# A change to a kernel

A Trainium2 kernel in Tile. Each change is traced through the code before it is run; then its result is given, and at the end why.

## The inputs

From the reference program:

~~~python
D_MODEL = 1024
BATCH = 1
SEQ = 256
DEPTH = 2
GRID_W = 64
CTX_LEN = 256
N_EVEN = (DEPTH + 1) // 2
N_ODD = DEPTH // 2
HEAD_DIM = 64
ATTN_HEADS = (D_MODEL // 2) // HEAD_DIM
ATTN_KV_HEADS = ATTN_HEADS // 4
ATTN_GROUP = ATTN_HEADS // ATTN_KV_HEADS
WINDOW = 128
ATTN_BLOCK = 128
ROPE_BASE = 10000.0
HGRN_EXPAND = 128
HGRN_WIDTH = D_MODEL // 2
HGRN_HEADS = HGRN_WIDTH // HGRN_EXPAND
HGRN_DK = HGRN_EXPAND
HGRN_DV = HGRN_EXPAND
CHUNK = 64
RET_HEADS = 4
RET_DK = D_MODEL // RET_HEADS
RET_DV = 2 * RET_DK
RET_BASE = 10000.0
FFN_HIDDEN = -(-8 * D_MODEL // (3 * 256)) * 256
A_Q = ATTN_HEADS * HEAD_DIM
A_KV = ATTN_KV_HEADS * HEAD_DIM
EVEN_PARTS = (('a_q', A_Q), ('a_k', A_KV), ('a_v', A_KV), ('b_q', HGRN_WIDTH), ('b_ff', HGRN_WIDTH),
              ('b_fb', HGRN_WIDTH), ('b_i', HGRN_WIDTH), ('b_g', HGRN_WIDTH))
EVEN_IN = A_Q + 2 * A_KV + 5 * HGRN_WIDTH
EVEN_OUT = A_Q + HGRN_HEADS * HGRN_DV
ODD_OUT = RET_HEADS * RET_DV
EPS = 1e-6
DN_HEADS = 8
def setup_inputs(seed=0):
    out = dict(first_inputs(seed))
    for name, value in second_inputs(seed + 1).items():
        if name != "x":
            out[name + "_2"] = value
    return out
def setup_inputs(seed=0):
    import zlib
    import numpy as np
    out = dict(_drawn_inputs(seed))
    spreads = {}
    factors = {'norm_g': 4.031,
     'attn_qk_norm_g': 8.0,
     'attn_sink': 8.0,
     'hgrn_out_norm_g': 8.0,
     'hgrn_lb': 8.0,
     'norm_mix_2': 4.818,
     'dn_norm_2': 7.643,
     'swa_q_norm_2': 8.0,
     'swa_k_norm_2': 8.0,
     'swa_sinks_2': 3.885,
     'norm_ffn_2': 3.041,
     'ffn_conv_b_2': 5.245}
    for name, (base, spread) in spreads.items():
        noise = np.random.default_rng([zlib.crc32(name.encode()), seed]).standard_normal(out[name].shape)
        drawn = base * np.exp(spread * noise) if base else spread * noise
        out[name] = jnp.asarray(drawn.astype(out[name].dtype))
    for name, factor in factors.items():
        out[name] = (out[name] * factor).astype(out[name].dtype)
    return out
~~~

## The kernel

This version passes the check below. Parts that the changes do not touch are left out, as marked.

~~~python
from contextlib import ExitStack, contextmanager
import numpy as np
import concourse.bass as bass
import concourse.tile as tile
from concourse import mybir
from concourse.ap import AP
from concourse._compat import with_exitstack
F32 = mybir.dt.float32
F32R = mybir.dt.float32r
I32 = mybir.dt.int32
AF = mybir.ActivationFunctionType
ALU = mybir.AluOpType
AX = mybir.AxisListType
PSUM = bass.MemoryType.PSUM
P = 128
D = 1024
NEG = -1.0e30
EPS = 1e-6
FFH = 2816
NFB = FFH // P
def _consts():
    c = {}
# ... lines 23 to 38 left out
    c["rmask"] = f(np.tile((np.arange(512) % 64 != 0)[None], (P, 1)))
# ... lines 40 to 43 left out
    for tb in range(2):
# ... lines 45 to 48 left out
    c["pinv"] = np.tile(pinv[None], (P, 1))
    groups = {"even": [k for k in c if k in ("rmask",) or k[:4] in ("acos", "asin")],
              "lev": [k for k in c if k.startswith("lev")]}
    groups["main"] = [k for k in c if not any(k in g for g in groups.values())]
    cols, arrs = {}, {}
    for g, names in groups.items():
        off = 0
        for k in names:
            cols[k] = (off, off + c[k].shape[1])
            off += c[k].shape[1]
        arrs[g] = np.ascontiguousarray(np.concatenate([c[k] for k in names], 1).astype(np.float32))
# ... lines 60 to 77 left out
_COLS, _ARRS = _consts()
def _rev(ap):
    dims = [list(d) for d in ap.ap]
    s, n = dims[-1]
    dims[-1] = [-s, n]
    return AP(ap.tensor, ap.offset + s * (n - 1), dims)
class Net:
    def __init__(self, ctx, tc, I, out):
        self.ctx, self.tc, self.nc, self.I, self.out = ctx, tc, tc.nc, I, out
        self.n = 0
        e = ctx.enter_context
        self.cp = e(tc.tile_pool(name="cp", bufs=1, reuse_waits="tile"))
        self.wp = e(tc.tile_pool(name="wp", bufs=2))
        self.st = e(tc.tile_pool(name="st", bufs=4))
        self.mpool = e(tc.tile_pool(name="mp", bufs=1, reuse_waits="tile"))
        self.gran, self.pool_every = 0, 4
    def t(self, pool, shape, dtype=F32, tag=None, bufs=None):
        self.n += 1
        kw = {} if bufs is None else {"bufs": bufs}
        return pool.tile(list(shape), dtype, tag=tag or f"u{self.n}", name=f"{tag or 'u'}_{self.n}", **kw)
    @contextmanager
    def psum(self, **banks):
        assert sum(banks.values()) == 8
        self.n += 1
        self.banks = banks
        with self.tc.tile_pool(name=f"ps{self.n}", bufs=1, space=PSUM, reuse_waits="tile") as self.ps:
            for tag in ("acc", "mod", "rc", "sm"):
                if tag in banks:
                    self.bank(tag)
            yield
    def bank(self, tag):
        if tag not in self.banks:
            tag = "acc" if tag == "mod" else "sm"
        return self.t(self.ps, [P, 512], tag=tag, bufs=self.banks[tag])
    def acc(self):
        return self.bank("acc")
    def sm(self):
        return self.bank("sm")
    def rc(self):
        return self.bank("rc")
    def sw(self):
        return self.bank("mod")
    def col(self, w=1, tag="col"):
        return self.t(self.st, [P, w], tag=f"{tag}{w}", bufs=8 if w == 1 else 3)
    def const(self, pool, group):
        a = _ARRS[group]
        ct = self.t(pool, a.shape, I32 if a.dtype == np.int32 else F32, tag=f"k_{group}", bufs=1)
        self.nc.sync.dma_start(ct, self.I[f"k_{group}"])
        return ct
    def c(self, name, group=None):
        a, b = _COLS[name]
        return (self.cmain if group is None else group)[:, a:b]
    def rsqrt(self, ss, w, scale):
        v = self.col(w, "rv")
        self.nc.gpsimd.tensor_scalar(v, ss, scale, EPS, ALU.mult, ALU.add)
        r = self.col(w, "rr")
        self.nc.gpsimd.tensor_tensor(r, v, self.neghalf[:, 0:w], ALU.pow)
        return r
    def split(self, hi, lo, src, lo_eng=None):
        self.nc.scalar.copy(hi, src)
        (lo_eng or self.nc.vector).tensor_tensor(lo, src, hi.bitcast(F32), ALU.subtract)
# ... lines 139 to 141 left out
        raw = v(self.t(self.wp, [P, 1024], tag="raw", bufs=4))
# ... lines 143 to 151 left out
    def mm3(self, out, ah, al, bh, bl, start, stop):
        mm = self.nc.tensor.matmul
        mm(out, lhsT=ah, rhs=bh, start=start, stop=False)
        mm(out, lhsT=ah, rhs=bl, start=False, stop=False)
        mm(out, lhsT=al, rhs=bh, start=False, stop=stop)
    def proj_tm(self, h, tbs, w, c0, cw, evac, rows=None, kbs=None, tail=0):
        kbs = list(range(w.shape[0] // P)) if kbs is None else list(kbs)
        per = min(len(kbs), 1024 // cw)
        outer = tail * per >= len(kbs)
        accs = {} if outer else {tb: self.acc() for tb in tbs}
        k0s = list(range(0, len(kbs), per))
        def load(k0):
            ks = kbs[k0:k0 + per]
            if rows is not None:
                srcs = rows(ks, c0, cw)
            else:
                s = w[ks[0] * P:(ks[-1] + 1) * P, c0:c0 + cw].rearrange("(k p) n -> p k n", p=P)
                srcs = [(0, P, 0, len(ks), s)]
            wh, wl = self.wload(srcs, len(ks), cw)
            return [(k, wh[:, j, :], wl[:, j, :]) for j, k in enumerate(ks)]
        def mul(tb, n, k, wh, wl):
            hh, hl = h(k)
            s = slice(n * P, n * P + P)
            self.mm3(accs[tb][:, :cw], hh[:, s], hl[:, s], wh, wl, k == kbs[0], k == kbs[-1])
        cut = len(k0s) - tail
        for k0 in k0s[:cut]:
            for kw in load(k0):
                for n, tb in enumerate(tbs):
                    mul(tb, n, *kw)
        last = [kw for k0 in k0s[cut:] for kw in load(k0)]
        for n, tb in enumerate(tbs):
            if outer:
                accs[tb] = self.acc()
            for kw in last:
                mul(tb, n, *kw)
            evac(tb, accs[tb][:, :cw])
    def proj_narrow(self, h, tbs, w, c0, cw, evac):
        for o in range(0, cw, 256):
            self.proj_tm(h, tbs, w, c0 + o, 256, lambda tb, pa, s=slice(o, o + 256): evac(tb, s, pa), tail=2)
    def wfm(self, w, c0):
        g = []
        for k0 in (0, 4):
            s = w[k0 * P:(k0 + 4) * P, c0:c0 + 256].rearrange("(k p) n -> p k n", p=P)
            g.append(self.wload([(0, P, 0, 4, s)], 4, 256))
        return lambda k: (g[k // 4][0][:, k % 4], g[k // 4][1][:, k % 4])
    def fm_block(self, h, t0, t1, wt, fb, out):
        s = slice(fb * P, fb * P + P)
        mm = self.nc.tensor.matmul
        for k in range(8):
            wh, wl = wt(k)
            hh, hl = h(k)
            mm(out, lhsT=wh[:, s], rhs=hh[:, t0:t1], start=k == 0, stop=False)
            mm(out, lhsT=wh[:, s], rhs=hl[:, t0:t1], start=False, stop=False)
            mm(out, lhsT=wl[:, s], rhs=hh[:, t0:t1], start=False, stop=k == 7)
    def fm_pair(self, h, T, w, c0):
        wt = self.wfm(w, c0)
        for f0 in range(0, 2, 512 // T):
            pa = self.acc().rearrange("p (f t) -> p f t", t=T)
            for f in range(512 // T):
                self.fm_block(h, 0, T, wt, f0 + f, pa[:, f])
            yield slice(f0, f0 + 512 // T), pa
    def setup(self):
        nc, I = self.nc, self.I
        self.cmain = self.const(self.cp, "main")
        self.ident = self.c("ident")
        self.neghalf = self.t(self.cp, [P, 40], tag="neghalf")
        nc.gpsimd.memset(self.neghalf, -0.5)
        self.half = self.t(self.cp, [P, 16], tag="half")
        nc.gpsimd.memset(self.half, 0.5)
        self.ones2 = self.t(self.cp, [P, 2], tag="ones2")
        nc.gpsimd.memset(self.ones2, 1.0)
        rows = self.t(self.wp, [P, 1024], tag="raw", bufs=4)[:96, :P]
        r8 = lambda a: a.rearrange("(k p) -> k p", p=P)
        self.vidx = {}
        at = 0
        def put(key, ap):
            nonlocal at
            n = ap.shape[0]
            nc.sync.dma_start(rows[at:at + n], ap)
            self.vidx[key] = at
            at += n
        put("c", I["c"].rearrange("o (k p) -> (o k) p", p=P))
        put("cc", r8(I["c_ctx"]))
        put("c2", I["c_2"].rearrange("o (k p) -> (o k) p", p=P))
        put("ng", I["norm_g"].rearrange("l s (k p) -> (l s k) p", p=P))
        put("nm", I["norm_mix_2"].rearrange("l (k p) -> (l k) p", p=P))
        put("nf", I["norm_ffn_2"].rearrange("l (k p) -> (l k) p", p=P))
        put("lb", I["hgrn_lb"].rearrange("l (k p) -> (l k) p", p=P))
        pt = self.sm()
        nc.tensor.transpose(pt[:, :at], rows[:at], self.ident[:at, :at])
        self.vc = self.t(self.cp, [P, 96], tag="vcols")
        nc.vector.tensor_copy(self.vc[:, :at], pt[:, :at])
        self.ones = self.t(self.cp, [P, 32], tag="ones")
        nc.gpsimd.memset(self.ones, 1.0)
        sil = self.sil = self.t(self.cp, [P, 24], tag="sil")
        nc.scalar.activation(sil, self.vc[:, 0:24], AF.Silu)
        self.cond = []
        for keys in ((0, 8), (16,)):
            s = self.t(self.cp, [P, 8, 32], tag=f"cond{len(self.cond)}")
            nc.gpsimd.memset(s, 0.0)
            for m, o in enumerate(keys):
                nc.vector.tensor_copy(s[:, :, m], sil[:, o:o + 8])
            self.cond.append(s)
    def vcol(self, key, i, n=8):
        a = self.vidx[key] + i * n
        return self.vc[:, a:a + n]
    def mods(self, w, bias, cond, nm):
        self.n += 1
        cols = self.t(self.mpool, [P, 2, 48], tag="modcols", bufs=4)
        dram = self.tc.dram_tile([nm, 6 * D], F32, name=f"moddram{self.n}")
        return {"w": w, "bias": bias, "cond": cond, "nm": nm, "cols": cols, "dram": dram}
    def mod_round(self, M, r, big=False):
        nc = self.nc
        w, cond = M["w"], M["cond"]
        pa = self.bank("mod")
        gw = 2 if big else 1
        for k in range(8):
            for g in range(0, 4, gw):
                raw = self.t(self.wp, [P, 1024], tag="raw", bufs=4) if big else self.t(self.mpool, [P, 512], tag="mraw", bufs=3)
                c0 = r * 2048 + g * 512
                nc.sync.dma_start(raw, w[k * P:k * P + P, c0:c0 + gw * 512])
                for q in range(gw):
                    nc.tensor.matmul(pa[32 * (g + q):32 * (g + q) + 32], lhsT=cond[:, k, :], rhs=raw[:, q * 512:q * 512 + 512],
                                     start=k == 0, stop=k == 7)
        self.mod_cols(M, r, pa, range(M["nm"]))
    def mod_sums(self, M, r, pool, v):
        nc = self.nc
        pa = self.bank("mod")
        for g in range(4):
            acc = self.t(pool, [P, 512], tag="macc", bufs=2)
            for k in range(8):
                raw = self.t(self.mpool, [P, 512], tag="mraw", bufs=3)
                c0 = r * 2048 + g * 512
                nc.sync.dma_start(raw, M["w"][k * P:k * P + P, c0:c0 + 512])
                if k:
                    nc.vector.scalar_tensor_tensor(acc, raw, v[:, k:k + 1], acc, ALU.mult, ALU.add)
                else:
                    nc.scalar.activation(acc, raw, AF.Copy, scale=v[:, 0:1])
            nc.tensor.matmul(pa[32 * g:32 * g + 32], lhsT=self.ones, rhs=acc, start=True, stop=True)
        self.mod_cols(M, r, pa, range(1))
    def mod_cols(self, M, r, pa, ms):
        nc = self.nc
        bias, cols, dram = M["bias"], M["cols"], M["dram"]
        row = self.t(self.mpool, [P, 512], tag="modrow", bufs=1)
        nc.gpsimd.memset(row, 0.0)
        for m in ms:
            src = bias[r * 2048:r * 2048 + 2048].rearrange("(g n) -> g n", n=512)
            nc.sync.dma_start(self.quads(row, m), src)
        nc.vector.tensor_tensor(row, pa, row, ALU.add)
        if r > 0:
            for m in ms:
                nc.sync.dma_start(dram[m, r * 2048:r * 2048 + 2048].rearrange("(g n) -> g n", n=512), self.quads(row, m))
        pt = self.bank("mod")
        for j in range(4):
            nc.tensor.transpose(pt[:, j * P:j * P + P], row[:, j * P:j * P + P], self.ident)
        v = pt.rearrange("p (j g q) -> p g j q", j=4, q=32)
        for m in ms:
            nc.vector.tensor_copy(cols[:, m, r * 16:r * 16 + 16].rearrange("p (g j) -> p g j", g=4), v[:, :, :, m])
    def quads(self, row, m):
        return row.rearrange("(g q) n -> g q n", q=32)[:, m]
    def modpair(self, cols, m, shift, scale, gain):
        a = self.t(self.mpool, [P, 8], tag="moda", bufs=4)
        self.nc.vector.scalar_tensor_tensor(a, cols[:, m, scale * 8:scale * 8 + 8], 1.0, gain, ALU.add, ALU.mult)
        return a, cols[:, m, shift * 8:shift * 8 + 8]
    def gate(self, pool, dram, m, sec, bufs=1):
        gt = self.t(pool, [P, D], tag="gate", bufs=bufs)
        self.nc.sync.dma_start(gt, dram[m, sec * D:sec * D + D].unsqueeze(0).to_broadcast([P, D]))
        return gt
    def square(self, x, pool, bufs=2):
        junk = self.t(pool, [P, x.shape[-1]], tag="xs", bufs=bufs)
        ss = self.col()
        self.nc.scalar.activation(junk, x, AF.Square, scale=float(D ** -0.5), accum_out=ss)
        return ss
    def norm_fm_rows(self, x, pool, bank="sm", part=EPS):
        nc = self.nc
        if isinstance(x, tuple):
            src, x = x[0], self.t(pool, [P, D], tag="xin", bufs=4)
            nc.sync.dma_start(x, src)
        ss = self.square(x if part is EPS else x[:, 512:], pool)
        rs = self.col(1, "rs")
        nc.gpsimd.tensor_scalar(ss, ss, part, None, ALU.add)
        nc.gpsimd.tensor_tensor(rs, ss, self.neghalf[:, 0:1], ALU.pow)
        diag = self.t(pool, [P, P], tag="diag", bufs=2)
        nc.vector.tensor_scalar(diag, self.ident, rs, None, ALU.mult)
        pts = []
        for half in range(2):
            pt = self.bank(bank)
            for j in range(4):
                k = half * 4 + j
                nc.tensor.matmul(pt[:, j * P:j * P + P], lhsT=x[:, k * P:k * P + P], rhs=diag, start=True, stop=True)
            pts.append(pt)
        return pts
    def norm_fm_cols(self, pts, ab, h, t0, pool):
        nc = self.nc
        a, b = ab
        hh, hl = h
        for half, pt in enumerate(pts):
            hf = self.t(pool, [P, 4, P], tag="hf", bufs=2)
            for j in range(4):
                k = half * 4 + j
                if j % 2:
                    nc.scalar.activation(hf[:, j], pt[:, j * P:j * P + P], AF.Identity, bias=b[:, k:k + 1], scale=a[:, k:k + 1])
                else:
                    nc.vector.tensor_scalar(hf[:, j], pt[:, j * P:j * P + P], a[:, k:k + 1], b[:, k:k + 1], ALU.mult, ALU.add)
# ... lines 356 to 359 left out
        def make(c0, last=False):
            def evac(tb, pa):
                w = pa.shape[-1]
                tmp = self.t(pool, [P, 512], tag="res", bufs=2)[:, :w]
                g = gt[tb // 2 * 2]
                nc.vector.tensor_tensor(tmp, pa, g[:, c0:c0 + w], ALU.mult)
                xc = x[tb][:, c0:c0 + w]
                (nc.vector if last and c0 else nc.gpsimd).tensor_tensor(xc, xc, tmp, ALU.add)
                if last:
                    (self.norm if c0 else self.norm_half)(tb)
            return evac
        return make
    def out_proj(self, h, tbs, w, x, gt, pool, rows=None, kbs=None):
        ev = self.residual(x, gt, pool)
        for c0 in (0, 512):
            self.proj_tm(h, tbs, w, c0, 512, ev(c0, True), rows=rows, kbs=kbs, tail=c0 // 128)
    def fm_tiles(self):
        hi, lo = self.hT
        return (hi, lo), lambda k: (hi[:, k], lo[:, k])
    def open_h(self, pool, T):
        self.T = T
        self.hT = tuple(self.t(pool, [P, 8, T], F32R, tag=nm) for nm in ("hTh", "hTl"))
    def scratch(self, x, ab):
        self.n += 1
        self.nx, self.nab, self.nss = x, ab(), {}
        self.ns = ExitStack()
        self.npool = self.ns.enter_context(self.tc.tile_pool(name=f"nm{self.n}", bufs=1, side="right", reuse_waits="tile"))
    def ffn(self, h, tbs, w_in, w_out, x, gt, follow, conv=None):
        nc, tc = self.nc, self.tc
        T = len(tbs) * P
        if follow:
            self.scratch(*follow)
        with tc.tile_pool(name=f"ff{self.n}", bufs=1, reuse_waits="tile") as pool:
            nb = 6 if T == 512 else 11
            gt = gt(pool)
            groups = [range(0, 6), range(6, 11)] if T == 512 else [range(0, 11)]
            for js in groups:
                hid = {}
                for j in js:
                    hi = self.t(pool, [P, 2, T], F32R, tag="hidh", bufs=nb)
                    lo = self.t(pool, [P, 2, T], F32R, tag="hidl", bufs=nb)
                    hid[j] = (hi, lo)
                    act = self.t(pool, [P, 2, T], tag="act", bufs=2)
                    c = (w_in, j * 256, FFH + j * 256)
                    for part, f, t, pa in self.first_pair(h, tbs, *c, pool, conv) if j == 0 else self.pairs(h, T, *c):
                        a = act[:, f, t]
                        if part == 1:
                            nc.vector.tensor_tensor(a, pa, a, ALU.mult)
                            self.split(hi[:, f, t], lo[:, f, t], a)
                        elif conv is None:
                            nc.scalar.activation(a, pa, AF.Silu)
                        else:
                            cv, cb = conv
                            for n, blk in enumerate(range(2 * j, 2 * j + 2)):
                                nc.vector.tensor_scalar(a[:, n], pa[:, n], cv[:, 2, blk:blk + 1], cb[:, blk:blk + 1], ALU.mult, ALU.add)
                                for s, tap in ((1, 1), (2, 0)):
                                    nc.vector.scalar_tensor_tensor(a[:, n, s:], pa[:, n, :T - s], cv[:, tap, blk:blk + 1], a[:, n, s:], ALU.mult, ALU.add)
                            nc.scalar.activation(a, a, AF.Silu)
                ev = self.residual(x, gt, pool)
                kbs = [2 * j + fb for j in js for fb in range(2)]
                for c0 in (0, 512):
                    end = js[-1] == 10
                    self.proj_tm(lambda k: (hid[k // 2][0][:, k % 2], hid[k // 2][1][:, k % 2]), tbs, w_out, c0, 512,
                                 ev(c0, end and follow is not None), kbs=kbs, tail=4 if end and c0 else 0)
    def pairs(self, h, T, w, *cols):
        for i, c0 in enumerate(cols):
            for fb, pa in self.fm_pair(h, T, w, c0):
                yield i, fb, slice(0, T), pa
    def first_pair(self, h, tbs, w, c0, c1, pool, together):
        nc = self.nc
        T = len(tbs) * P
        banks = [self.rc().rearrange("p (f t) -> p f t", t=T) for _ in range(2)] if together else None
        got = []
        def rows(ks, _, cw):
            return [(0, P, 0, len(ks), w[ks[0] * P:(ks[-1] + 1) * P, c:c + 256].rearrange("(k p) n -> p k n", p=P), slice(i * 256, i * 256 + 256))
                    for i, c in enumerate((c0, c1))]
        def evac(tb, pa):
            raw = self.t(pool, [P, 512], tag="res", bufs=2)
            nc.scalar.copy(raw, pa)
            t = slice(tb * P, tb * P + P)
            pt = None if together else self.sm().rearrange("p (i f t) -> p i f t", i=2, f=2)
            for i in range(2):
                for f in range(2):
                    nc.tensor.transpose(banks[i][:, f, t] if together else pt[:, i, f], raw[:, (2 * i + f) * P:(2 * i + f) * P + P], self.ident)
            got.append((t, pt))
        self.proj_tm(h, tbs, w, 0, 512, evac, rows=rows, tail=4)
        for t, pt in [(slice(0, T), banks)] if together else got:
            for i in range(2):
                yield i, slice(0, 2), t, pt[i] if together else pt[:, i]
    def bcast_rows(self, pool, ap, w, tag):
        r = self.t(pool, [P, w], tag=tag, bufs=1)
        self.nc.sync.dma_start(r, ap.unsqueeze(0).to_broadcast([P, w]))
        return r
    def softmax_rows(self, S, p, nmx, rs, scale, negsink):
        nc = self.nc
        nc.vector.tensor_reduce(nmx, S, AX.X, ALU.max, negate=True)
        nc.vector.tensor_scalar(nmx, nmx, scale, negsink, ALU.mult, ALU.min)
        nc.scalar.activation(p, S, AF.Exp, bias=nmx, scale=scale, accum_out=rs)
    def even(self, h, M, load, follow):
        nc, tc, I = self.nc, self.tc, self.I
        w = I["even_w_in"][0]
        TBS = [0, 1, 2, 3]
        AQ, AK, BQ, BFF, BFB, BI, BG = 0, 512, 768, 1280, 1792, 2304, 2816
        pool = lambda nm, **kw: tc.tile_pool(name=nm, bufs=1, reuse_waits="tile", **kw)
# ... lines 464 to 482 left out
            def gates_in(pair):
                for nm, c0 in (("ff", BFF), ("fb", BFB), ("q", BQ)):
                    st = src[nm, pair] = half(nm)
                    wt = self.wfm(w, c0 + pair * 256)
                    for fb in range(2):
                        pa = self.acc()
                        self.fm_block(h, 0, 512, wt, fb, pa)
                        nc.scalar.activation(st[fb], pa, AF.Copy, scale=0.5 if nm == "q" else 1.0)
# ... lines 491 to 497 left out
                    def ev_kv(tb, c, pa):
                        nc.scalar.copy(raw[tb][:, 512:], pa[:, :P])
                        nc.scalar.copy(av[:, tb], pa[:, P:])
# ... lines 501 to 532 left out
                def ev_g(tb, c, pa):
                    g = gs[tb][:, c]
                    nc.scalar.activation(g, pa, AF.Tanh, scale=0.5)
                    nc.vector.scalar_tensor_tensor(g, g, 1.0, pa, ALU.add, ALU.mult)
                    g2 = g.rearrange("p (h d) -> p h d", d=P)
                    nc.gpsimd.tensor_tensor(g2, g2, gain.unsqueeze(1).to_broadcast([P, 2, P]), ALU.mult)
# ... lines 539 to 551 left out
    def even_out(self, y, M, x, follow):
        nc, tc, I = self.nc, self.tc, self.I
        wo = I["even_w_out"][0]
        def rows(ks, c0, cw):
            r = []
            for i, k in enumerate(ks):
                if k < 4:
                    r.append((0, 64, i, i + 1, wo[k * 64:k * 64 + 64, c0:c0 + cw].unsqueeze(1)))
                    r.append((64, P, i, i + 1, wo[256 + k * 64:256 + k * 64 + 64, c0:c0 + cw].unsqueeze(1)))
                else:
                    r.append((0, P, i, i + 1, wo[k * P:k * P + P, c0:c0 + cw].unsqueeze(1)))
            return r
        self.scratch(x, follow)
        with tc.tile_pool(name="evo", bufs=1, reuse_waits="tile") as rp:
            gates = {2 * m: self.gate(rp, M["dram"], m, 2, 2) for m in range(2)}
            self.out_proj(y, [0, 1, 2, 3], wo, x, gates, rp, rows=rows)
    def hgrn_head(self, hp, ke, imask, hd, raw, lo2, hi2, v):
# ... lines 569 to 573 left out
        T = lambda: self.t(hp, [P, 512], tag="T", bufs=3)
        A = [self.t(hp, [P, 512], tag=f"A{d}{hd % 2}") for d in range(2)]
# ... lines 576 to 587 left out
        for d, kk in enumerate(sig):
            C = T() if d else C0
# ... lines 590 to 599 left out
            E = T()
# ... lines 601 to 615 left out
        for d in range(2):
            S = self.rc()
# ... lines 618 to 646 left out
        for n0 in (0, 4):
            U = [self.rc() for _ in range(2)]
# ... lines 649 to 667 left out
        for tb in range(4):
# ... lines 669 to 682 left out
        rs = self.rsqrt(ss, 4, 1.0 / P)
        nc.vector.tensor_tensor(tb3(sig[1]), tb3(o), rs.unsqueeze(2).to_broadcast([P, 4, P]), ALU.mult)
        yield
    def even_prep(self, ap, ke, raw, qT, kT):
        nc, I = self.nc, self.I
        gain = self.t(ap, [P, 10, 64], tag="qkg")
# ... lines 689 to 691 left out
        for tb in (2, 3, 0, 1):
# ... lines 693 to 730 left out
    def even_attention(self, ap, qT, kT, av, tbs):
        nc, tc, I = self.nc, self.tc, self.I
# ... lines 733 to 737 left out
        def scores(tb, g0, kv):
# ... lines 739 to 742 left out
            for g in range(2):
                S = self.sm()[:, :nk]
# ... lines 745 to 774 left out
        before = None
        for u in [(tb, g0, kv) for tb in tbs for g0 in (0, 2) for kv in range(2)]:
# ... lines 777 to 779 left out
            before = now
            yield
        output(*before)
    def load_x(self, pool, src, tag):
        r = []
        for tb in range(2):
            xt = self.t(pool, [P, D], tag=f"{tag}{tb}")
            self.nc.sync.dma_start(xt, src[tb * P:tb * P + P])
            r.append(xt)
        return r
    def norm_half(self, tb):
        if tb < len(self.nx):
            ss = self.square(self.nx[tb][:, :512], self.npool)
            self.nc.gpsimd.tensor_scalar(ss, ss, EPS, None, ALU.add)
            self.nss[tb] = ss
    def norm(self, tb):
        if tb < len(self.nx):
            pts = self.norm_fm_rows(self.nx[tb], self.npool, part=self.nss[tb])
            self.norm_fm_cols(pts, self.nab[tb // 2], self.hT, tb * P, self.npool)
    def normed(self):
        self.ns.close()
        return self.fm_tiles()[1]
    def layer_even(self, M, load):
        I = self.I
        TBS = [0, 1, 2, 3]
        cols = M["cols"]
        src = [I[nm][0, tb * P:tb * P + P] for nm in ("x", "ctx") for tb in range(2)]
        self.scratch([(a,) for a in src], lambda: None)
        pts = [self.norm_fm_rows(a, self.npool, banks) for a, banks in zip(self.nx, ("acc", "rc", "sm", "sm"))]
        self.mod_round(M, 0, big=True)
        ab = [self.modpair(cols, m, 0, 1, self.vcol("ng", 0)) for m in range(2)]
        for tb in TBS:
            self.norm_fm_cols(pts[tb], ab[tb // 2], self.hT, tb * P, self.npool)
        return lambda: self.even(self.normed(), M, load, lambda: [self.modpair(cols, m, 3, 4, self.vcol("ng", 1)) for m in range(2)])
    def even_ffn(self, x, M, M1, M2, M3, mp):
        I = self.I
        TBS = [0, 1, 2, 3]
        h = self.normed()
        self.mod_round(M1, 0)
        with self.tc.high_priority(-3000):
            for m, rs in ((M1, (1, 2)), (M2, (0, 1, 2)), (M3, (0, 1, 2))):
                for r in rs:
                    self.mod_sums(m, r, mp, self.sil[:, 0:8] if m is M1 else self.sil[:, 16:24])
        self.ffn(h, TBS, I["ffn_w_in"][0], I["ffn_w_out"][0], x, lambda p: {tb: self.gate(p, M["dram"], tb // 2, 5, 2) for tb in (0, 2)},
                 (x, lambda: [self.modpair(M1["cols"], m, 0, 1, self.vcol("ng", 2)) for m in range(2)]))
    def odd(self, h, x, M):
        nc, tc, I = self.nc, self.tc, self.I
        w, wo = I["odd_w_in"][0], I["odd_w_out"][0]
        TBS = [0, 1, 2, 3]
        with tc.tile_pool(name="od", bufs=1, reuse_waits="tile") as op:
            rope = self.const(op, "rope")
            co, si = rope[:, 0:256], rope[:, 256:512]
            for hp2 in range(2):
                yh = self.t(op, [P, 8, 256], F32R, tag="oyh", bufs=1)
                yl = self.t(op, [P, 8, 256], F32R, tag="oyl", bufs=1)
                for hd in (2 * hp2, 2 * hp2 + 1):
                    dec = self.t(op, [P, 4, 256], tag="dec", bufs=2)
                    nc.sync.dma_start(dec, I["k_dec"][:, hd * 1024:hd * 1024 + 1024].rearrange("p (s t) -> p s t", s=4))
                    v = self.t(op, [P, 4, 512], tag="ov", bufs=2)
                    self.proj_tm(h, TBS, w, 2048 + hd * 512, 512, lambda tb, pa: nc.scalar.copy(v[:, tb], pa), tail=0 if hd else 4)
                    fm = {}
                    for nm, c0, T in (("q", 0, 256), ("k", 1024, 512)):
                        wt = self.wfm(w, c0 + hd * 256)
                        tl = self.t(op, [P, 2, T], tag=f"o{nm}", bufs=2)
                        pas = []
                        for fb in range(2):
                            pa = self.acc()
                            self.fm_block(h, 0, T, wt, fb, pa[:, :T])
                            pas.append(pa)
                        if T == 512:
                            for fb in range(2):
# ... lines 851 to 866 left out
                    for s2 in range(2):
                        S = self.sm()
# ... lines 869 to 875 left out
                    for tb in range(2):
# ... lines 877 to 881 left out
                        nc.scalar.activation(y, o, AF.Square, accum_out=ss)
                        rs = self.rsqrt(ss, 1, 1.0 / 512)
                        nc.vector.scalar_tensor_tensor(y, o, rs, gs[:, tb], ALU.mult, ALU.mult)
                        py = self.sm()
                        for j in range(4):
# ... lines 887 to 889 left out
                if hp2 == 0:
                    gate = self.gate(op, M["dram"], 0, 2)
                else:
                    self.scratch(x[:2], lambda: [self.modpair(M["cols"], 0, 3, 4, self.vcol("ng", 3))])
                ev = self.residual(x, {0: gate}, op)
                for c0 in (0, 512):
                    self.proj_tm(lambda k, a=yh, b=yl: (a[:, k], b[:, k]), [0, 1], wo[hp2 * 1024:hp2 * 1024 + 1024], c0, 512, ev(c0, hp2 > 0),
                                 tail=hp2 * c0 // 128)
    def layer_odd(self, x, M, M1, done, room):
        I = self.I
        h = self.normed()
        done()
        self.odd(h, x, M)
        h = self.normed()
        self.setup2(room("c2"))
        self.open_h(room("h2"), 256)
        self.ffn(h, [0, 1], I["ffn_w_in"][1], I["ffn_w_out"][1], x, lambda p: {0: self.gate(p, M["dram"], 0, 5)},
                 (x[:2], lambda: [self.modpair(M1["cols"], 0, 0, 1, self.vcol("nm", 0))]))
    def setup2(self, cp):
        nc, I = self.nc, self.I
# ... lines 910 to 915 left out
        for i, nm in enumerate(("m_gt", "m_le")):
            nc.vector.tensor_copy(self.swmask[:, i * P:i * P + P], self.c(nm))
        with self.tc.tile_pool(name="s2", bufs=1, reuse_waits="tile") as sp:
# ... lines 919 to 961 left out
    def mixer2(self, h, x, M, l):
        nc, tc, I = self.nc, self.tc, self.I
        w = I["w_in_2"][l]
        TBS = [0, 1]
        Z, AB, SQ, SK, GA, GB = 3072, 4096, 4112, 5136, 5392, 6416
        pool = lambda name, **kw: tc.tile_pool(name=name, bufs=1, reuse_waits="tile", **kw)
        def gates(dst, c0):
            for hf in range(2):
                s = slice(hf * 512, hf * 512 + 512)
                self.proj_tm(h, TBS, w, c0 + hf * 512, 512, lambda tb, pa, s=s: nc.scalar.activation(dst[tb][:, s], pa, AF.Tanh, scale=0.5))
# ... lines 972 to 976 left out
                def ev_k(tb, pa):
                    nc.scalar.copy(sraw[tb][:, 1024:], pa[:, :256])
                    nc.vector.tensor_copy(dn.abr[:, tb], pa[:, 256:])
                def kab(ks, c0, cw):
                    r = lambda a, n: w[ks[0] * P:(ks[-1] + 1) * P, a:a + n].rearrange("(k p) n -> p k n", p=P)
                    return [(0, P, 0, len(ks), r(SK, 256), slice(0, 256)), (0, P, 0, len(ks), r(AB, 16), slice(256, 272))]
# ... lines 983 to 1017 left out
                def ev_z(tb, pa, hf=hf):
                    g = gz[tb][:, hf * 512:hf * 512 + 512].rearrange("p (h d) -> p h d", d=P)
                    pz = pa.rearrange("p (h d) -> p h d", d=P)
                    nc.scalar.activation(g, pz, AF.Tanh, scale=0.5)
                    nc.vector.scalar_tensor_tensor(g, g, 1.0, pz, ALU.add, ALU.mult)
                    nc.gpsimd.tensor_tensor(g, g, gain.unsqueeze(1).to_broadcast([P, 4, P]), ALU.mult)
# ... lines 1024 to 1039 left out
                        def ev_b(tb, pa, hf=hf):
                            c = yb[tb][:, hf * 512:hf * 512 + 512]
                            nc.vector.scalar_tensor_tensor(c, c, 1.0, pa, ALU.add, ALU.mult)
# ... lines 1043 to 1047 left out
                def ev_a(tb, pa, hf=hf):
                    c = yb[tb][:, hf * 512:hf * 512 + 512]
                    a = ga[tb][:, hf * 512:hf * 512 + 512]
                    nc.vector.scalar_tensor_tensor(a, a, 1.0, pa, ALU.add, ALU.mult)
                    nc.gpsimd.tensor_tensor(a, a, c, ALU.add)
                    pt = self.sm()
                    for j in range(4):
                        nc.tensor.transpose(pt[:, j * P:j * P + P], a[:, j * P:j * P + P], self.ident)
                    s = slice(tb * P, tb * P + P)
                    self.split(mh[:, hf * 4:hf * 4 + 4, s], ml[:, hf * 4:hf * 4 + 4, s], pt.rearrange("p (j t) -> p j t", t=P))
# ... lines 1058 to 1064 left out
        nc, I = self.nc, self.I
# ... lines 1066 to 1074 left out
        for tb in range(2):
# ... lines 1076 to 1106 left out
    def swa(self, ap, sraw, heads, out):
# ... lines 1108 to 1110 left out
        def queries(tb, kv):
            qh, ql = (self.t(ap, [P, 4, P], F32R, tag=nm, bufs=2) for nm in ("sqh", "sql"))
            pq = self.sm()
            for j in range(4):
                h0 = (kv * 8 + 2 * j) * 64
                nc.tensor.transpose(pq[:, j * P:j * P + P], sraw[tb][:, h0:h0 + P], self.ident)
            self.split(qh, ql, pq.rearrange("p (h t) -> p h t", t=P))
            return qh, ql
        def scores(tb, kv, gg, qh, ql):
# ... lines 1120 to 1125 left out
            for g0 in range(0, 4, per):
                S = self.sm()
                mask = (self.swmask[:, 256 - nk:] if tb else self.swmask[:, P:]).unsqueeze(1).to_broadcast([P, per, nk])
                nc.tensor.matmul(S, lhsT=self.identr, rhs=mask, start=True, stop=False)
                for j in range(per):
                    for i, (q, k) in enumerate(((qh, kTh), (qh, kTl), (ql, kTh))):
                        nc.tensor.matmul(S[:, j * nk:j * nk + nk], lhsT=q[r, g0 + j], rhs=k[r, kv, 0:nk],
                                         start=False, stop=j == per - 1 and i == 2)
# ... lines 1134 to 1138 left out
                for j in range(per):
                    g = g0 + j
                    nc.scalar.activation(Pm[:, g], S3[:, j], AF.Exp, bias=nmx[:, g:g + 1], scale=qso[:, g:g + 1], accum_out=rsum[:, g:g + 1])
            nc.vector.tensor_tensor(es, so, nmx, ALU.add)
            nc.scalar.activation(es, es, AF.Exp)
# ... lines 1144 to 1160 left out
        before = None
        for tb in range(2):
            for kv in range(2):
                q = queries(tb, kv)
                for gg in range(2):
# ... lines 1166 to 1168 left out
                    before = now
                    yield
        output(*before)
    def layer2(self, x, l, M, M1):
        I, cols = self.I, M["cols"]
        self.mixer2(self.normed(), x, M, l)
        h = self.normed()
        fcv = self.convs[l][1]
        self.ffn(h, [0, 1], I["w_up_2"][l], I["w_down_2"][l], x, lambda p: {0: self.gate(p, M["dram"], 0, 5)},
                 M1 and (x, lambda: [self.modpair(M1["cols"], 0, 0, 1, self.vcol("nm", l + 1))]), conv=(fcv[:, 0:3], fcv[:, 3]))
    def run(self):
        tc, nc, I = self.tc, self.nc, self.I
        with ExitStack() as right:
            pool = lambda st, name: st.enter_context(tc.tile_pool(name=name, bufs=1, side="right", reuse_waits="tile"))
            cx, h1 = ExitStack(), ExitStack()
            with self.psum(acc=2, sm=3, rc=2, mod=1):
                self.setup()
                M = [self.mods(I["mod_w"][l], I["mod_b"][l], self.cond[0], 2) for l in range(2)]
                M += [self.mods(I["w_ada_2"][l], I["b_ada_2"][l], self.cond[1], 1) for l in range(2)]
                self.open_h(h1.enter_context(tc.tile_pool(name="h1", bufs=1, reuse_waits="tile")), 512)
                even = self.layer_even(M[0], lambda: self.load_x(pool(right, "xp"), I["x"][0], "x") + self.load_x(pool(cx, "cx"), I["ctx"][0], "c"))
                even = even()
                x = next(even)
            with self.psum(acc=4, sm=3, mod=1), h1, cx:
                next(even, None)
                with tc.tile_pool(name="ma", bufs=1, reuse_waits="tile") as mp:
                    self.even_ffn(x, *M, mp)
                    self.layer_odd(x, M[1], M[2], cx.close, lambda nm: pool(right, nm))
            with self.psum(acc=3, sm=2, rc=2, mod=1):
                self.layer2(x[:2], 0, M[2], M[3])
                self.layer2(x[:2], 1, M[3], None)
                for tb in range(2):
                    nc.sync.dma_start(self.out[0, tb * P:tb * P + P], x[tb])
class Delta:
    def __init__(self, net, pool, h, w, l):
        self.net, self.nc, self.op, self.h, self.w, self.l = net, net.nc, pool, h, w, l
        net.n += 1
        self.ldram = net.tc.dram_tile([P, 1024], F32, name=f"ldram{net.n}")
        self.tdram = [net.tc.dram_tile([P, 256], F32, name=f"tdram{net.n}_{i}") for i in range(2)]
        self.cols8 = {nm: net.t(pool, [P, 2, 8], tag=f"d{nm}")
                      for nm in ("beta", "g", "gc", "neg", "k1", "kss", "ke", "tj", "sq", "kp", "qe")}
        self.gl = net.t(pool, [P, 8, 2, 2], tag="dgl")
        self.abr = net.t(pool, [P, 2, 16], tag="abr")
        self.kf, self.kT, self.wT, self.q = ([net.t(pool, [P, 4, P], tag=f"{nm}{pr}") for pr in range(4)] for nm in ("kf", "kT", "wT", "q"))
        self.W, self.LT, self.R = ([net.t(pool, [P, 4, 64], tag=f"{nm}{pr}") for pr in range(4)] for nm in ("W", "LT", "R"))
    def B(self, tag, bufs=2, pool=None):
        return self.net.t(pool or self.op, [P, 4, P], tag=tag, bufs=bufs)
    def pr8(self, nm, pr):
        return self.cols8[nm][:, :, 2 * pr:2 * pr + 2].rearrange("p t h -> p h t")
    @staticmethod
    def u3(a):
        return a.rearrange("p (u t) -> p u t", t=P)
    @staticmethod
    def uc(a):
        return a[:, :256].rearrange("p (u t) -> p u t", t=64)
    def chunks(self, out, l, r):
        for u in range(4):
            for c in range(2):
                s = slice(c * 64, c * 64 + 64)
                self.nc.tensor.matmul(out[s, u * 64:u * 64 + 64], lhsT=l(u, s), rhs=r(u, s), start=True, stop=True)
        return self.uc(out)
    @staticmethod
    def u4(a):
        return a.rearrange("p (h b) t -> p h b t", b=2)
    def wide(self, nm, pr, n=P):
        return self.pr8(nm, pr).unsqueeze(3).to_broadcast([P, 2, 2, n])
    def gates(self):
        net, nc, I, l = self.net, self.nc, self.net.I, self.l
# ... lines 1237 to 1239 left out
        wide = lambda v: v.unsqueeze(1).to_broadcast([P, 2, 8])
        nc.scalar.activation(beta, self.abr[:, :, 8:], AF.Tanh, scale=0.5)
        nc.vector.tensor_scalar(beta, beta, 0.5, 0.5, ALU.mult, ALU.add)
        nc.vector.tensor_tensor(a, self.abr[:, :, :8], wide(db), ALU.add)
        nc.scalar.activation(e, a, AF.Abs)
        nc.scalar.activation(e, e, AF.Exp, scale=-1.0)
# ... lines 1246 to 1252 left out
        for i, nm in enumerate(("tri", "blk")):
            for tb in range(2):
                nc.tensor.matmul(pg[:, i * 16 + tb * 8:i * 16 + tb * 8 + 8], lhsT=net.c(nm), rhs=g[:, tb], start=True, stop=True)
        for tb in range(2):
# ... lines 1257 to 1268 left out
        dcv, _ = net.convs[self.l]
        for _, pa in net.fm_pair(self.h, 256, self.w, c0 + pair * 256):
# ... lines 1271 to 1279 left out
    def row_sums(self, pr, G):
        for u in range(4):
            hd, tb = 2 * pr + u // 2, u % 2
            self.nc.tensor.matmul(G[:, u * P:u * P + P], lhsT=self.cols8["g"][:, tb, hd:hd + 1].to_broadcast([P, P]),
                                  rhs=self.net.c("tri"), start=True, stop=True)
        return self.u3(G)
    def keys(self, pr):
# ... lines 1287 to 1303 left out
        G = self.chunks(net.rc(), lambda u, s: self.cols8["g"][s, hd(u)[0], hd(u)[1]:hd(u)[1] + 1].to_broadcast([64, 64]), lambda u, s: net.c("trc")[s])
# ... lines 1305 to 1337 left out
    def levels(self, vp, prs):
        net, nc, u3, u4 = self.net, self.nc, self.u3, self.u4
        R, LT = self.R, self.LT
# ... lines 1341 to 1356 left out
        for pr in prs:
            F = self.full[pr % 2]
# ... lines 1359 to 1380 left out
    def values(self, pr):
        net, nc, u3, u4 = self.net, self.nc, self.u3, self.u4
        vf = self.B("tmp")
        self.conv_silu(2048, pr, vf, nc.vector)
        vp = net.sm()
        for u in range(4):
            nc.tensor.transpose(vp[:, u * P:u * P + P], vf[:, u], net.ident)
        nc.vector.tensor_tensor(u4(self.kf[pr]), u4(u3(vp)), self.wide("sq", pr), ALU.mult)
# ... lines 1389 to 1391 left out
        for tb in range(2):
# ... lines 1393 to 1435 left out
    def turn(self, ys):
        net, nc = self.net, self.nc
        hi, lo = ([net.t(self.op, [P, 2, 2, P], F32R, tag=f"{nm}{pr}") for pr in range(4)] for nm in ("kT", "q"))
        for tb, g, y in ys:
            py = net.sm()
            for i in range(4):
                nc.tensor.transpose(py[:, i * P:i * P + P], y[:, i], net.ident)
            for j in range(2):
                v = py[:, j * 256:j * 256 + 256].rearrange("p (h t) -> p h t", t=P)
                net.split(hi[2 * g + j][:, :, tb], lo[2 * g + j][:, :, tb], v)
        flat = lambda a, i: a[:, i].rearrange("p b t -> p (b t)")
        return lambda k: (flat(hi[k // 2], k % 2), flat(lo[k // 2], k % 2))
@with_exitstack
def tile_net(ctx: ExitStack, tc: tile.TileContext, ins, out: bass.AP):
    Net(ctx, tc, ins, out).run()
_INS = ["x", "c", "ctx", "c_ctx", "mod_w", "mod_b", "norm_g", "ffn_w_in", "ffn_w_out", "even_w_in", "even_w_out",
# ... lines 1452 to 1455 left out
def kernel(**inputs):
# ... lines 1457 to 1464 left out
    for key, a in arrays.items():
        ins[key[3:-5]] = nc.dram_tensor(key, a.shape, mybir.dt.from_np(a.dtype), kind="ExternalInput").ap()
    out = nc.dram_tensor("out_0_dram", (1, 256, D), F32, kind="ExternalOutput").ap()
# ... lines 1468 to 1472 left out
~~~

## The check

Each version is built for the chip and then run in the instruction-level simulator with its race detector on. The run must end, and the outputs must be finite and agree with the reference within bounds. A version can fail by a data race, a semaphore race, a deadlock, NaN or inf, wrong values, a read of memory that it has not written, or a refusal by the build. The simulator fills memory that was never written with NaN and refuses most reads of bytes that still belong to an earlier tile. Tile gives a tile its slot at its first write; tiles of one tag take their slots in the order in which the code first writes them, while other ready work may be reordered; a deadlock over slots is found when the kernel is built.

## Change 1, to the kernel above

~~~diff
--- before.py
+++ after.py
@@ -1,4 +1,5 @@
 from contextlib import ExitStack, contextmanager
+from itertools import chain
 import numpy as np
 import concourse.bass as bass
 import concourse.tile as tile
@@ -241,17 +242,20 @@
         nc.tensor.transpose(pt[:, :at], rows[:at], self.ident[:at, :at])
         self.vc = self.t(self.cp, [P, 96], tag="vcols")
         nc.vector.tensor_copy(self.vc[:, :at], pt[:, :at])
-        self.ones = self.t(self.cp, [P, 32], tag="ones")
-        nc.gpsimd.memset(self.ones, 1.0)
-        sil = self.sil = self.t(self.cp, [P, 24], tag="sil")
+        self.ones = self.t(self.cp, [P, 2, 32], tag="ones")
+        nc.gpsimd.memset(self.ones, 0.0)
+        for m in range(2):
+            nc.gpsimd.memset(self.ones[:, m, m:m + 1], 1.0)
+        sil = self.t(self.cp, [P, 24], tag="sil")
         nc.scalar.activation(sil, self.vc[:, 0:24], AF.Silu)
-        self.cond = []
+        self.cond, self.vs = [], []
         for keys in ((0, 8), (16,)):
             s = self.t(self.cp, [P, 8, 32], tag=f"cond{len(self.cond)}")
             nc.gpsimd.memset(s, 0.0)
             for m, o in enumerate(keys):
                 nc.vector.tensor_copy(s[:, :, m], sil[:, o:o + 8])
             self.cond.append(s)
+            self.vs.append([sil[:, o:o + 8] for o in keys])
     def vcol(self, key, i, n=8):
         a = self.vidx[key] + i * n
         return self.vc[:, a:a + n]
@@ -259,7 +263,7 @@
         self.n += 1
         cols = self.t(self.mpool, [P, 2, 48], tag="modcols", bufs=4)
         dram = self.tc.dram_tile([nm, 6 * D], F32, name=f"moddram{self.n}")
-        return {"w": w, "bias": bias, "cond": cond, "nm": nm, "cols": cols, "dram": dram}
+        return {"w": w, "bias": bias, "cond": self.cond[cond], "vs": self.vs[cond], "nm": nm, "cols": cols, "dram": dram}
     def mod_round(self, M, r, big=False):
         nc = self.nc
         w, cond = M["w"], M["cond"]
@@ -274,21 +278,29 @@
                     nc.tensor.matmul(pa[32 * (g + q):32 * (g + q) + 32], lhsT=cond[:, k, :], rhs=raw[:, q * 512:q * 512 + 512],
                                      start=k == 0, stop=k == 7)
         self.mod_cols(M, r, pa, range(M["nm"]))
-    def mod_sums(self, M, r, pool, v):
+    def mod_sums(self, M, r, pool):
         nc = self.nc
         pa = self.bank("mod")
+        vs = M["vs"][:M["nm"] if r == 0 else 1]
         for g in range(4):
-            acc = self.t(pool, [P, 512], tag="macc", bufs=2)
+            accs = [self.t(pool, [P, 512], tag=f"macc{m}", bufs=2 - m) for m in range(len(vs))]
             for k in range(8):
                 raw = self.t(self.mpool, [P, 512], tag="mraw", bufs=3)
                 c0 = r * 2048 + g * 512
                 nc.sync.dma_start(raw, M["w"][k * P:k * P + P, c0:c0 + 512])
-                if k:
-                    nc.vector.scalar_tensor_tensor(acc, raw, v[:, k:k + 1], acc, ALU.mult, ALU.add)
-                else:
-                    nc.scalar.activation(acc, raw, AF.Copy, scale=v[:, 0:1])
-            nc.tensor.matmul(pa[32 * g:32 * g + 32], lhsT=self.ones, rhs=acc, start=True, stop=True)
-        self.mod_cols(M, r, pa, range(1))
+                for v, acc in zip(vs, accs):
+                    if k:
+                        nc.vector.scalar_tensor_tensor(acc, raw, v[:, k:k + 1], acc, ALU.mult, ALU.add)
+                    else:
+                        nc.scalar.activation(acc, raw, AF.Copy, scale=v[:, 0:1])
+            for m, acc in enumerate(accs):
+                nc.tensor.matmul(pa[32 * g:32 * g + 32], lhsT=self.ones[:, m], rhs=acc, start=m == 0, stop=m == len(accs) - 1)
+            if g == 3:
+                self.mod_cols(M, r, pa, range(len(vs)))
+            yield
+    def fill(self, n):
+        for _ in range(n):
+            next(self.todo, None)
     def mod_cols(self, M, r, pa, ms):
         nc = self.nc
         bias, cols, dram = M["bias"], M["cols"], M["dram"]
@@ -381,7 +393,7 @@
         self.hT = tuple(self.t(pool, [P, 8, T], F32R, tag=nm) for nm in ("hTh", "hTl"))
     def scratch(self, x, ab):
         self.n += 1
-        self.nx, self.nab, self.nss = x, ab(), {}
+        self.nx, self.nab, self.nss = x, ab, {}
         self.ns = ExitStack()
         self.npool = self.ns.enter_context(self.tc.tile_pool(name=f"nm{self.n}", bufs=1, side="right", reuse_waits="tile"))
     def ffn(self, h, tbs, w_in, w_out, x, gt, follow, conv=None):
@@ -399,6 +411,7 @@
                     hi = self.t(pool, [P, 2, T], F32R, tag="hidh", bufs=nb)
                     lo = self.t(pool, [P, 2, T], F32R, tag="hidl", bufs=nb)
                     hid[j] = (hi, lo)
+                    self.fill(2 if T == 512 else 1)
                     act = self.t(pool, [P, 2, T], tag="act", bufs=2)
                     c = (w_in, j * 256, FFH + j * 256)
                     for part, f, t, pa in self.first_pair(h, tbs, *c, pool, conv) if j == 0 else self.pairs(h, T, *c):
@@ -788,6 +801,8 @@
             r.append(xt)
         return r
     def norm_half(self, tb):
+        if tb == 0:
+            self.nab = self.nab()
         if tb < len(self.nx):
             ss = self.square(self.nx[tb][:, :512], self.npool)
             self.nc.gpsimd.tensor_scalar(ss, ss, EPS, None, ALU.add)
@@ -815,11 +830,7 @@
         I = self.I
         TBS = [0, 1, 2, 3]
         h = self.normed()
-        self.mod_round(M1, 0)
-        with self.tc.high_priority(-3000):
-            for m, rs in ((M1, (1, 2)), (M2, (0, 1, 2)), (M3, (0, 1, 2))):
-                for r in rs:
-                    self.mod_sums(m, r, mp, self.sil[:, 0:8] if m is M1 else self.sil[:, 16:24])
+        self.todo = chain.from_iterable(self.mod_sums(m, r, mp) for m, rs in ((M1, (0, 1, 2)), (M2, (0, 1, 2)), (M3, (0, 1, 2))) for r in rs)
         self.ffn(h, TBS, I["ffn_w_in"][0], I["ffn_w_out"][0], x, lambda p: {tb: self.gate(p, M["dram"], tb // 2, 5, 2) for tb in (0, 2)},
                  (x, lambda: [self.modpair(M1["cols"], m, 0, 1, self.vcol("ng", 2)) for m in range(2)]))
     def odd(self, h, x, M):
@@ -837,6 +848,7 @@
                     nc.sync.dma_start(dec, I["k_dec"][:, hd * 1024:hd * 1024 + 1024].rearrange("p (s t) -> p s t", s=4))
                     v = self.t(op, [P, 4, 512], tag="ov", bufs=2)
                     self.proj_tm(h, TBS, w, 2048 + hd * 512, 512, lambda tb, pa: nc.scalar.copy(v[:, tb], pa), tail=0 if hd else 4)
+                    self.fill(1)
                     fm = {}
                     for nm, c0, T in (("q", 0, 256), ("k", 1024, 512)):
                         wt = self.wfm(w, c0 + hd * 256)
@@ -1183,8 +1195,8 @@
             cx, h1 = ExitStack(), ExitStack()
             with self.psum(acc=2, sm=3, rc=2, mod=1):
                 self.setup()
-                M = [self.mods(I["mod_w"][l], I["mod_b"][l], self.cond[0], 2) for l in range(2)]
-                M += [self.mods(I["w_ada_2"][l], I["b_ada_2"][l], self.cond[1], 1) for l in range(2)]
+                M = [self.mods(I["mod_w"][l], I["mod_b"][l], 0, 2) for l in range(2)]
+                M += [self.mods(I["w_ada_2"][l], I["b_ada_2"][l], 1, 1) for l in range(2)]
                 self.open_h(h1.enter_context(tc.tile_pool(name="h1", bufs=1, reuse_waits="tile")), 512)
                 even = self.layer_even(M[0], lambda: self.load_x(pool(right, "xp"), I["x"][0], "x") + self.load_x(pool(cx, "cx"), I["ctx"][0], "c"))
                 even = even()
~~~

### Trace

1. The hunks in order.
 - Import: `chain`.
 - `setup`: `self.ones` becomes [128, 2, 32], zeros with a 1 at `[:, m, m]`. `sil` becomes local and `self.vs` holds slices of it.
 - `mods`: takes an index, and stores `cond` and `vs`.
 - `mod_sums`: becomes a generator with four yields. It has tags `macc0` (2 slots) and `macc1` (1 slot), and up to two matmuls per quadrant of the `mod` bank.
 - `fill`: new; advances `self.todo`.
 - `scratch`: stores the callable; `norm_half` calls it at `tb == 0`.
 - `ffn`: `fill(2)` or `fill(1)` per `j`.
 - `even_ffn`: `mod_round(M1, 0)` and the low-priority block become `self.todo`.
 - `odd`: `fill(1)` per head.
 - `run`: passes 0 and 1 to `mods`.

2. Setup. `nc.gpsimd.memset(self.ones, 0.0)` writes 64 floats per partition, then two one-column memsets write `[:, 0, 0]` and `[:, 1, 1]`. These overlap the first memset, in the same partitions and through one tracked tile, so the order is kept. `self.ones[:, m]` is [128, 32], one stationary operand of 32 columns with a contiguous run, which is legal. The slices in `self.vs` are [0:8], [8:16] and [16:24] of `sil`, written by the Silu activation before any use. Among printed lines only `mod_sums` reads `self.ones`, and the old reads of `self.sil` are gone. Unprinted lines cannot be checked for either name.

3. Do the right vectors reach the right module? Index 0 gives `vs` of two entries, matching the old `self.sil[:, 0:8]` for M1 plus the context vector. Index 1 gives `[sil[:, 16:24]]`, matching M2 and M3. `M["vs"][:M["nm"] if r == 0 else 1]` gives two for M1 round 0 and one otherwise. That equals the old coverage: `mod_round(M1, 0)` did `range(2)` and the later rounds did `range(1)`.

4. One unit by hand: M1, r=0, g=0. `accs` holds `macc0` and `macc1`, each [128, 512]. At k=0 ScalarE writes both from `raw`, scaled by `v[:, 0:1]`. At k=1..7 VectorE adds `raw * v[:, k]` in place. `mraw` has three slots and each tile is released after both readers. Two matmuls then write `pa[0:32]`: m=0 with start, m=1 with start False and stop.

5. Does the second matmul accumulate properly? The Trainium skill's PSUM page says a `first_mm` matmul clears bits for the bank over the quadrants it writes, then overwrites and sets bits. The m=1 matmul covers the same 32 partitions and 512 columns, so it adds. Row 0 gets sum(acc0)+0 and row 1 gets 0+sum(acc1); rows 2 to 31 are zeros. At g=1 the start clears quadrant 1 only and leaves quadrant 0's data. By g=3 all 128 partitions are written, so `nc.vector.tensor_tensor(row, pa, row, ALU.add)` reads nothing unwritten.

6. `mod_cols` reads row 32g+m through `quads(row, m)` and, after the transposes, `v[:, :, :, m]`. Those are the rows of step 5. The sum of `raw * v` over k and partitions equals what `mod_round` formed on the PE. With one vector, start and stop are both true and row 0 is right. The old form filled all 32 rows alike, but only m rows are read.

7. Are there enough fills? Rounds: 3 for M1, 3 for M2, 3 for M3, four units each, 36 in all. In `even_ffn`, T=512, `j` runs 0..5 and 6..10: 11 × 2 = 22. `odd` has four heads: 26. The `ffn` of `layer_odd` has T=256 and 11 trips: 37. Unit 36 comes at j=9 there, inside both `ma` and the second `psum`. The 37th `next` and those in `layer2` get None. `if g == 3: self.mod_cols(...)` stands before the `yield`, so no tail is left over.

8. Are results written before each read in program order? M1 is units 1 to 12, done at j=5 of `even_ffn`; its modpair comes in the last group's `norm_half(0)`, and its dram sections 2 and 5 are read later. M2 round 0 is units 13 to 16, done at j=7, and its modpair comes in `layer_odd`'s ffn. M2 ends at 24, in head 1 of `odd`, before `layer2(0)` reads its dram. M3 ends at 36, before its modpair and gates in the third phase. Every read follows its write.

9. Deferred `nab`. Is it called exactly once, and before use? `norm` needs `self.nss[tb]`, which only `norm_half` sets; `evac` runs `norm_half` for c0=0 over all tb from 0, then `norm` for c0=512. In `ffn`, `last` is set only in the group ending at 10, so once per scratch. In `odd` it is set only for `hp2 > 0`, where `scratch` was just called. `layer_even` passes `lambda: None` and calls `norm_fm_cols` with its own `ab`, so that lambda is never invoked. The `ffn` of the final `layer2` has follow None, so neither function runs there. `mixer2`'s scratch call is not printed; the need for `nss` implies the same order.

10. The `moda` tag has four slots. Two tiles for `layer_even`, two for `even_out`, two for `even_ffn`, then single ones: each reused slot belongs to a norm whose columns are already emitted. Calling later only moves the first write after more releases.

11. Could the single `mod` bank lock up? `pa` is now held over four units with other work between. At the start of `odd`, 22 units are done, so M2 r=2 (units 21 to 24) still holds it; at `setup2` M3 r=0 does. Printed code there takes `acc` and `sm`; `rc` falls back to `sm`, and the norms default to `sm`. `sw()` has no printed caller; lines 851 to 889 of `odd` and `setup2` are partly left out and cannot be ruled on. Inside a round, `pt = self.bank("mod")` waits for `pa`, whose last reader is the add emitted just above, so that wait closes.

12. `macc1` with one slot: its next first write, by ScalarE at the following g, waits for the m=1 matmul of the previous g, emitted earlier and depending on nothing later. No cycle. `modrow` likewise waits for transposes and DMAs already emitted.

13. Space: `ma` grows from two 2 KiB tiles to three, +2 KiB per partition, and `ones` by 128 B. The total cannot be formed because `wload` and the constant widths are left out. Operands are legal: VectorE reads only `pa` from PSUM in `mod_cols`, and GpSimd touches SBUF only.

14. Weighing. No fault was found on printed lines. The riskiest new access is the `mod` bank held across fills into `odd` and `setup2`, closed on printed lines by their use of `acc` and `sm` only. Next is the lazily produced M1 data, closed by 12 units being emitted by j=5. The residual doubts are the 2 KiB of SBUF and the unseen lines. The forecast is that the version passes.

Verdict before the run: it passes the check (chance of passing: 80 in 100).

### Result

The version passed the check.

## Why change 1 passed

A near version read memory that it had not written, or went out of bounds:

~~~text
RuntimeError: Attempt to read data for sbuf tensor modcols_20_111 (id: 17) accessed memory that's uninitialized
~~~

From that version to this one:

~~~diff
--- before.py
+++ after.py
@@ -394,5 +394,5 @@
     def scratch(self, x, ab):
         self.n += 1
-        self.nx, self.nab, self.nss = x, ab(), {}
+        self.nx, self.nab, self.nss = x, ab, {}
         self.ns = ExitStack()
         self.npool = self.ns.enter_context(self.tc.tile_pool(name=f"nm{self.n}", bufs=1, side="right", reuse_waits="tile"))
@@ -802,4 +802,6 @@
         return r
     def norm_half(self, tb):
+        if tb == 0:
+            self.nab = self.nab()
         if tb < len(self.nx):
             ss = self.square(self.nx[tb][:, :512], self.npool)
@@ -847,5 +849,5 @@
                     v = self.t(op, [P, 4, 512], tag="ov", bufs=2)
                     self.proj_tm(h, TBS, w, 2048 + hd * 512, 512, lambda tb, pa: nc.scalar.copy(v[:, tb], pa), tail=0 if hd else 4)
-                    self.fill(2)
+                    self.fill(1)
                     fm = {}
                     for nm, c0, T in (("q", 0, 256), ("k", 1024, 512)):
~~~

The change drops `self.mod_round(M1, 0)` from `even_ffn`, so M1's first columns now come only from `self.fill(2 if T == 512 else 1)`. The place that could most easily break is the `modpair` that `even_ffn` passes as `follow`: it reads `cols[:, m, 8:16]`, which M1 round 0 writes through `mod_cols`.

In the near version `scratch` called `ab()` at once, and `ffn` runs `self.scratch(*follow)` before its first `fill`. No unit of `mod_sums` had been emitted, so the read came before its writer in program order. The message names `modcols_20`, and that is M1's: `self.n` stands at 16 after `psum` and `setup`, and each call of `mods` adds two, so the first call names `modcols_18` and the second, M1's, `modcols_20`. The later reads of M1's columns have their rounds emitted by then.

Here `scratch` keeps the callable, and `self.nab = self.nab()` runs in `norm_half(0)`. That happens in the group `range(6, 11)`, after 22 units; round 0 is units 1 to 4, done at j=1. `norm` then finds the pairs made. The change of `fill(2)` to `fill(1)` in `odd` comes later and does not bear on this.

The rule, from the code and the message, is that a read must follow its write in the order the code emits them; Tile tracks dependencies but does not make a later write come first. In the kernel before the change, `mod_round(M1, 0)` ahead of `self.ffn` protected the same immediate `ab()`.

The trace in hindsight. The forecast was right. Steps 8 and 9 decided it: M1's 12 units are emitted by j=5, and the deferred `nab` is called once, before `norm` uses it. Recounted, the units come to 36, with 22 after `even_ffn`, 26 after `odd` and the last at j=9 of the next `ffn`.

One sentence of step 13 is false: in `mod_cols` VectorE reads not only `pa` from PSUM but also `pt`, through `v` in the `tensor_copy`. Each of these instructions has one PSUM input, so its conclusion that the operands are legal stands. Step 14 ranked the held `mod` bank above the lazily produced data, while the near run failed on the latter.

Steps 9, 11 and 13 touched left-out lines (`mixer2`, `odd`, `setup2`, `wload`). The result settles for the simulator that the extra SBUF fits and that the held bank causes no deadlock; a chip run is not run.

To carry over. When an upfront computation becomes a generator drained piece by piece, find each reader that evaluates its result early, such as a callable called at the start of a phase, and count that enough pieces are emitted before it.
